# A change to a kernel

A Trainium2 kernel in raw Bass. Each change is traced through the code before it is run; then its result is given, and at the end why.

## The inputs

From the reference program:

~~~python
D_MODEL = 1024
BATCH = 1
SEQ = 512
DEPTH = 2
RMS_EPS = 1e-6
LN_EPS = 1e-5
MIX_WIDTH = D_MODEL
POOL_WIDTH = MIX_WIDTH // 2
POOL_WINDOWS = (2, 4, 8, 16)
POOL_GROUPS = len(POOL_WINDOWS)
POOL_GROUP_DIM = POOL_WIDTH // POOL_GROUPS
SSM_WIDTH = MIX_WIDTH - POOL_WIDTH
SSM_GROUP_DIM = 16
SSM_GROUPS = SSM_WIDTH // SSM_GROUP_DIM
SSM_STATE = 64
DT_MIN = 0.001
DT_MAX = 0.1
CONV_CHANNELS = D_MODEL
CONV_KERNEL = 31
N_EVEN = (DEPTH + 1) // 2
N_ODD = DEPTH // 2
HEAD_DIM = 64
D_FF = 2816
ROPE_THETA = 10000.0
NORM_EPS = 1e-6
NEG_INF = -1e30
A_HEADS = 4
A_VDIM = 2 * HEAD_DIM
A_OUT = A_HEADS * A_VDIM
A_QBLOCK = 128
A_SIZES = (2 * A_HEADS * HEAD_DIM, 2 * A_HEADS * HEAD_DIM, A_OUT)
A_COLS = sum(A_SIZES)
B_HEADS = 8
B_DIM = B_HEADS * HEAD_DIM
B_W_RANK = 64
B_A_RANK = 64
B_G_RANK = 128
B_GN_EPS = 64e-5
B_SIZES = (B_DIM, B_DIM, B_DIM, B_W_RANK, B_A_RANK, B_G_RANK)
B_COLS = sum(B_SIZES)
AB_COLS = A_COLS + B_COLS
C_HEADS = 8
C_KV_GROUPS = 2
CMP_BLOCK = 32
def setup_inputs(seed=0):
    out = dict(first_inputs(seed))
    for name, value in second_inputs(seed + 1).items():
        if name != "x":
            out[name + "_2"] = value
    return out
def setup_inputs(seed=0):
    import zlib
    import numpy as np
    out = dict(_drawn_inputs(seed))
    spreads = {}
    factors = {'ssm_a_re': 64.0,
     'conv_ln_b': 4.896,
     'ffa_norm_2': 4.165,
     'ffb_norm_2': 5.979,
     'diff_subln_2': 21.805,
     'rwkv_a0_2': 3.754,
     'rwkv_kk_2': 5.02,
     'rwkv_ka_2': 2.889,
     'rwkv_lnw_2': 33.538,
     'rwkv_lnb_2': 34.207,
     'nsa_pe_k_2': 64.0,
     'nsa_pe_v_2': 34.576,
     'mlstm_conv_b_2': 64.0,
     'mlstm_ig_b_2': 64.0,
     'mlstm_norm_2': 64.0,
     'final_norm_2': 7.474,
     'ssm_b_re': 2.973,
     'ssm_b_im': 2.998,
     'ssm_c_re': 2.967,
     'ssm_c_im': 2.964,
     'cd_w_in_2': 4.65,
     'cd_w_out_2': 3.624,
     'nsa_w1_k_2': 8.0,
     'nsa_w2_k_2': 8.0,
     'nsa_w1_v_2': 5.131,
     'nsa_w2_v_2': 3.847,
     'mlstm_conv_w_2': 8.0,
     'mlstm_fg_b_2': 8.0}
    for name, (base, spread) in spreads.items():
        noise = np.random.default_rng([zlib.crc32(name.encode()), seed]).standard_normal(out[name].shape)
        drawn = base * np.exp(spread * noise) if base else spread * noise
        out[name] = jnp.asarray(drawn.astype(out[name].dtype))
    for name, factor in factors.items():
        out[name] = (out[name] * factor).astype(out[name].dtype)
    return out
~~~

## The kernel

This version passes the check below. Parts that the changes do not touch are left out, as marked.

~~~python
from contextlib import ExitStack
import math
import numpy as np
import concourse.bass as bass
from concourse import mybir
F32 = mybir.dt.float32
FR = mybir.dt.float32r
I32 = mybir.dt.int32
ACT = mybir.ActivationFunctionType
ALU = mybir.AluOpType
AX = mybir.AxisListType.X
MUL, ADD, SUB, MAX, MIN = ALU.mult, ALU.add, ALU.subtract, ALU.max, ALU.min
P = 128
T = 512
NT = T // P
# ... lines 16 to 34 left out
CONSTS = [
    ("ident", 128), ("ones", 128), ("invpos", 64), ("mask16", 16), ("sign", 1), ("bones", 128), ("rot", 128), ("cos", 512), ("sin", 512),
    ("ccos", 31), ("csin", 31), ("negmask", 128), ("cmpmask", 4 * 32), ("cmprow", 4),
# ... lines 38 to 45 left out
class Count:
    def __init__(self, sem):
        self.sem, self.n, self.value = sem, 0, {}
    def up(self, *names, by=1):
        self.n += by
        for name in names:
            self.value[name] = self.n
        return self.sem, by
# ... lines 54 to 57 left out
    def now(self):
# ... lines 59 to 67 left out
    def wait_ge(self, sem, value):
        if value > self.met.get(sem.name, 0):
            self.met[sem.name] = value
            self.e.wait_ge(sem, value)
class Done:
    def then_inc(self, sem, by):
        return self
class Counting:
    def wait_ge(self, sem, value):
        return None
# ... lines 78 to 83 left out
    def activation(self, out, in_, func, bias=0.0, scale=1.0, accum_out=None):
        return Done()
# ... lines 86 to 109 left out
class Kernel:
    def __init__(self, nc, io, ctx):
# ... lines 112 to 122 left out
        before = (nc.sbuf_base + 31) // 32 * 32
# ... lines 124 to 127 left out
        mem = self.mem = ctx.enter_context(nc.sbuf_tensor("mem", [P, self.total], F32))
# ... lines 129 to 153 left out
        self.weights, self.first = weight_order(io)
# ... lines 155 to 163 left out
        self.P, self.V, self.A, self.G = (self.counts[n] for n in "PVAG")
# ... lines 165 to 178 left out
    def cc(self, name, i=0, n=None):
        n = dict(CONSTS)[name] if n is None else n
        return self.cst[:, CC[name] + i:CC[name] + i + n]
# ... lines 182 to 186 left out
    def take(self, w, name, emptied_by, bank=None):
        if bank is None:
            bank = self.cycle[self.at % len(self.cycle)]
            self.at += 1
        if bank in self.held:
            count, last = self.held[bank]
            w.wait_ge(*count[last])
        self.held[bank] = (emptied_by, name)
        self.bank[name] = bank
        return self.ps[:, bank, :]
# ... lines 197 to 201 left out
    def __init__(self, K, top=0):
        self.K, self.top = K, top
# ... lines 204 to 214 left out
def weight_order(io):
    out, first = [], {}
    def rows(name, which, n=1024, at=0, i=None, gpsimd=False):
# ... lines 218 to 223 left out
    first[0] = len(out)
# ... lines 225 to 228 left out
    first[1] = len(out)
# ... lines 230 to 233 left out
    def swiglu(s, n, i):
        first[s] = len(out)
# ... lines 236 to 243 left out
    first[4] = len(out)
# ... lines 245 to 251 left out
    first[7] = len(out)
# ... lines 253 to 256 left out
    nsa = [(io["nsa_w1"][kv, c], 1024, False) for kv in range(2) for c in range(4)]
# ... lines 258 to 264 left out
    return out, first
def b(ap, shape, at):
    return ap.unsqueeze(at).to_broadcast(shape)
# ... lines 268 to 276 left out
def tt(w, out, a, b, op, *names):
    w.wait_ge(*w.own.now)
    w.e.tensor_tensor(out, a, b, op).then_inc(*w.own.up(*names))
def ts(w, out, a, s0, s1, op0, op1, *names):
    w.wait_ge(*w.own.now)
    if op1 is None:
        w.e.tensor_scalar(out, a, s0, None, op0).then_inc(*w.own.up(*names))
    else:
        w.e.tensor_scalar(out, a, s0, s1, op0, op1).then_inc(*w.own.up(*names))
def stt(w, out, a, s, b, op0, op1, *names):
    w.wait_ge(*w.own.now)
    w.e.scalar_tensor_tensor(out=out, in0=a, scalar=s, in1=b, op0=op0, op1=op1).then_inc(*w.own.up(*names))
def recip(w, out, a, *names):
    w.wait_ge(*w.own.now)
    w.e.reciprocal(out, a).then_inc(*w.own.up(*names))
def copy(w, out, a, *names):
    w.wait_ge(*w.own.now)
    w.e.tensor_copy(out, a).then_inc(*w.own.up(*names))
def memset(w, out, value, *names):
    w.wait_ge(*w.own.now)
    w.e.memset(out, value).then_inc(*w.own.up(*names))
def reduce(w, out, a, op, *names):
    w.wait_ge(*w.own.now)
    w.e.tensor_reduce(out, a, AX, op).then_inc(*w.own.up(*names))
def scan(w, out, a, b, init, op0, op1, *names):
    w.wait_ge(*w.own.now)
    w.e.tensor_tensor_scan(out, a, b, init, op0, op1).then_inc(*w.own.up(*names))
def act(w, out, a, func, *names, bias=0.0, scale=1.0, accum_out=None):
    w.wait_ge(*w.own.now)
    if accum_out is None:
        w.e.activation(out, a, func, bias=bias, scale=scale).then_inc(*w.own.up(*names))
    else:
        w.e.activation(out, a, func, bias=bias, scale=scale, accum_out=accum_out).then_inc(*w.own.up(*names))
def weights_hi(K, w, upto):
    K_A = K.A
    while K.made_hi < min(upto, len(K.weights)):
        c = K.made_hi
        n = K.weights[c][1]
        w.wait_ge(*K.counts[f"raw{c % NR}"][c])
        if c >= NH:
            w.wait_ge(*K.P["w", c - NH])
        w.e.activation(K.wts[c % NH].h[:, 0:n], K.raws[c % NR][:, 0:n], ACT.Copy).then_inc(*K_A.up(("w", c)))
        K.made_hi += 1
def weights_lo(K, w, upto):
    while K.made_lo_v < min(upto, len(K.weights)):
        c = K.made_lo_v
        n, gpsimd = K.weights[c][1:]
        if not gpsimd:
            t = K.wts[c % NH].cols(0, n)
            w.wait_ge(*K.A["w", c])
            w.e.tensor_tensor(t.l, K.raws[c % NR][:, 0:n], t.hf, SUB).then_inc(*K.V.up(("w", c)))
        K.made_lo_v += 1
# ... lines 329 to 342 left out
def linear(K, w, name, n_out, kt, xs, ready, emptied_by, banks=None):
    for o in range(n_out):
        acc = K.take(w, (name, o), emptied_by, bank=banks and banks[o])
# ... lines 346 to 355 left out
def linear_tok(K, w, name, n, xs, ready, emptied_by):
    accs = [K.take(w, (name, t), emptied_by) for t in range(NT)]
    for k0 in range(0, 8, 2):
        c, ap = next_weights(K, w)
        for k in (k0, k0 + 1):
            count, event = ready(k)
            w.wait_ge(*count[event])
            for t in range(NT):
                done = mm3(w.e, accs[t][:, 0:n], xs[k].cols(t * P, P), ap.cols((k - k0) * n, n), k == 0, k == 7)
        ends = [(name, t) for t in range(NT)] if k0 == 6 else []
# ... lines 366 to 375 left out
def square_scalar(K, w, s, k, ss, sq, scale=1.0):
    if k > 2:
        w.wait_ge(*K.G["ss", s, k - 2])
    w.e.activation(sq[k % 2] if k else ss, K.x[:, k, :], ACT.Square, scale=scale).then_inc(*K.A.up(("sq", s, k)))
def square_gpsimd(K, w, s, k, ss, sq):
    if k:
        w.wait_ge(*K.A["sq", s, k])
        w.wait_ge(*K.G.now)
        w.e.tensor_tensor(ss, ss, sq[k % 2], ADD).then_inc(*K.G.up(("ss", s, k)))
def gained_scalar(K, w, s, k, gain):
    w.e.activation(K.h[k].h, K.x[:, k, :], ACT.Copy, scale=gain(k)).then_inc(*K.A.up(("h", s, k)))
# ... lines 387 to 391 left out
    acc = K.take(w, ("ms", s), K.V)
    w.wait_ge(*K.G["ss", s, 7])
    mm(w.e, acc, K.cc("ones"), ss, True, True).then_inc(*K.P.up(("ms", s)))
def norm_columns_tensor(K, w, s):
    acc = K.take(w, ("msT", s), K.V)
    for t in range(NT):
        done = mm(w.e, acc[:, t:t + 1], K.ss[:, t * P:(t + 1) * P], K.cc("ones", 0, 1), True, True)
    done.then_inc(*K.P.up(("msT", s)))
def rstd_vector(K, w, name, out, acc, scale, eps):
    w.wait_ge(*K.P[name])
    w.wait_ge(*K.V.now)
    w.e.tensor_scalar(out, acc, scale, eps, MUL, ADD).then_inc(*K.V.up(name))
    w.wait_ge(*K.V.now)
# ... lines 405 to 408 left out
def enter_vector(K, w, s, columns=False):
    weights_lo(K, w, K.first[s] + 3)
# ... lines 411 to 414 left out
def enter_scalar(K, w, s, columns=False):
    weights_hi(K, w, K.first[s] + 3)
# ... lines 417 to 419 left out
def final_tensor(K, w, s):
    acc = K.take(w, ("msT", s), K.V)
    w.wait_ge(*K.G["ss", s, 6])
    for t in range(NT):
        mm(w.e, acc[:, t:t + 1], K.ss[:, t * P:(t + 1) * P], K.cc("ones", 0, 1), t == 0, False)
    w.wait_ge(*K.A["sq", s, 7])
    for t in range(NT):
        done = mm(w.e, acc[:, t:t + 1], K.sq[1][:, t * P:(t + 1) * P], K.cc("ones", 0, 1), False, True)
    done.then_inc(*K.P.up(("msT", s)))
    acc = K.take(w, "final_factor", K.V)
    w.wait_ge(*K.V["final_spread"])
    mm(w.e, acc, K.cc("ones"), K.nb[0], True, True).then_inc(*K.P.up("final_factor"))
def final_vector(K, w, s, gain):
    rstd_vector(K, w, ("msT", s), K.rT, K.acc("msT", s)[:, 0:4], 1.0 / 1024, 1e-6)
    w.wait_ge(*K.A["rstd", ("msT", s)])
    tt(w, K.nb[0].rearrange("p (t n) -> p t n", t=NT), b(K.cc("ident"), [P, NT, P], 1), b(K.rT, [P, NT, P], 2), MUL,
# ... lines 436 to 451 left out
def out_vector(K, w, s, chunks, nxt, gain, factor=None):
# ... lines 453 to 471 left out
def out_gpsimd(K, w, s, chunks, nxt, summed=8):
# ... lines 473 to 522 left out
def even_tensor(K, w):
    E, e = K.even, w.e
# ... lines 525 to 527 left out
    for k in range(8):
        w.wait_ge(*K.A["sq", 0, k])
        for t in range(NT):
# ... lines 531 to 544 left out
        acc = K.take(w, ("InT", n), K.A, bank=3 + n % 3)
# ... lines 546 to 583 left out
    E = K.even
    acc = K.take(w, ("mixed", o), K.V, bank=4 + o)
# ... lines 586 to 589 left out
    E, e = K.even, w.e
# ... lines 591 to 601 left out
    E, e = K.even, w.e
    acc = K.take(w, ("s5", tl), K.A, bank=tl)
# ... lines 604 to 611 left out
def exp_small(w, E, out, in_, *names):
    t0, t1, t2 = E.v[6:9]
    ts(w, t0, in_, 1.0 / math.log(2.0), -126.0, MUL, MAX)
    ts(w, t0, t0, 126.0, 12582912.0, MIN, ADD)
    ts(w, t0, t0, -12582912.0, None, ADD, None)
    stt(w, t1, t0, -0.693359375, in_, MUL, ADD)
    stt(w, t1, t0, 2.12194440e-4, t1, MUL, ADD)
    ts(w, t1, t1, -0.7, 0.7, MAX, MIN)
    ts(w, t2, t1, 1.0 / 5040, None, MUL, None)
    for c in (1.0 / 720, 1.0 / 120, 1.0 / 24, 1.0 / 6, 0.5, 1.0):
        stt(w, t2, t2, c, t1, ADD, MUL)
    ts(w, E.v[12].bitcast(I32), t0, 127.0, 8388608.0, ADD, MUL)
    stt(w, out, t2, 1.0, E.v[12], ADD, MUL, *names)
def even_angles(K, w):
    E = K.even
# ... lines 627 to 631 left out
    ts(w, t0, t3, 1.0 / (2 * math.pi), 12582912.0, MUL, ADD)
    ts(w, t0, t0, -12582912.0, None, ADD, None)
    stt(w, t3, t0, -6.28125, t3, MUL, ADD)
    stt(w, t3, t0, -(2 * math.pi - 6.28125), t3, MUL, ADD)
    ts(w, t3, t3, 3.1415925, -3.1415925, MIN, MAX, "angle")
def even_factors(K, w):
    E = K.even
# ... lines 639 to 643 left out
    ts(w, nr, nr, -1.0, None, ADD, None)
# ... lines 645 to 649 left out
    recip(w, t0, t0)
# ... lines 651 to 659 left out
    E = K.even
# ... lines 661 to 675 left out
def even_inputs(K, w):
    E = K.even
# ... lines 678 to 688 left out
    ts(w, qi, qi, K.cc("sign"), -1.0, MUL, MUL)
    ts(w, pr, pr, K.cc("sign"), None, MUL, None)
    ts(w, pi, pi, -1.0, None, MUL, None)
# ... lines 692 to 703 left out
    E = K.even
# ... lines 705 to 732 left out
    E = K.even
# ... lines 734 to 749 left out
    E = K.even
    w.wait_ge(*K.P["even_u", o])
    acc, factor = positions(K.acc("even_u", o)), positions(K.rstd)
    tt(w, E.us[:, o, :].rearrange("p (j c) -> p j c", j=LC), acc, factor, MUL, ("even_u", o))
def even_z_vector(K, w, o):
    E = K.even
# ... lines 756 to 758 left out
    E = K.even
# ... lines 760 to 778 left out
def even_vector(K, w):
    E = K.even
    c = K.first[0]
# ... lines 782 to 792 left out
    tt(w, E.spread.rearrange("p (t n) -> p t n", t=NT), b(K.cc("ident"), [P, NT, P], 1), b(E.root, [P, NT, P], 2), MUL,
       "even_spread")
    w.wait_ge(*K.A["turn"])
    ts(w, E.turn, E.turn, -1.0, math.pi / 2, MUL, ADD, "quarter")
# ... lines 797 to 865 left out
    E = K.even
# ... lines 867 to 869 left out
    E = K.even
# ... lines 871 to 879 left out
    E = K.even
# ... lines 881 to 888 left out
def even_scalar(K, w):
    E, e = K.even, w.e
    c = K.first[0]
# ... lines 892 to 961 left out
    for o in range(4):
# ... lines 963 to 966 left out
        e.activation(E.gate, K.acc("even_gate", o), ACT.Sigmoid).then_inc(*K.A.up(("even_gate", o)))
# ... lines 968 to 991 left out
    E = K.even
# ... lines 993 to 997 left out
    E, e = K.even, w.e
# ... lines 999 to 1003 left out
def even_gpsimd(K, w):
    E, e = K.even, w.e
    c = K.first[0]
# ... lines 1007 to 1010 left out
    w.wait_ge(*K.G.now)
# ... lines 1012 to 1058 left out
def odd_tensor(K, w):
    E, e = K.odd, w.e
# ... lines 1061 to 1084 left out
    for t in range(NT):
# ... lines 1086 to 1088 left out
    acc = K.take(w, "ln_factor", K.V)
# ... lines 1090 to 1095 left out
    E = K.odd
    acc = K.take(w, ("taps", o), K.V)
# ... lines 1098 to 1108 left out
    E, e = K.odd, w.e
# ... lines 1110 to 1117 left out
def taps_vector(K, w, o, first, last):
    for k in range(first, last):
# ... lines 1120 to 1133 left out
def odd_vector(K, w):
    E, e = K.odd, w.e
    c = K.first[1]
# ... lines 1137 to 1165 left out
    ts(w, E.mean, K.acc("total"), 1.0 / 1024, None, MUL, None, "total")
# ... lines 1167 to 1176 left out
    tt(w, E.spread.rearrange("p (t n) -> p t n", t=NT), b(K.cc("ident"), [P, NT, P], 1), b(E.root, [P, NT, P], 2), MUL,
# ... lines 1178 to 1199 left out
def diags_scalar(K, w, o):
    E = K.odd
    for k in range(on_vector(o), 31):
        before = E.turn(o, k) - NDIAG
# ... lines 1204 to 1206 left out
        w.e.activation(d.h, K.cc("ident"), ACT.Copy, scale=E.taps.hf[:, i:i + 1]).then_inc(*K.A.up())
        w.e.activation(d.l, K.cc("ident"), ACT.Copy, scale=E.taps.lf[:, i:i + 1]).then_inc(*K.A.up(("diags", o)))
def odd_z_scalar(K, w, o):
    E = K.odd
    w.wait_ge(*K.V["odd_z", o])
    w.e.activation(E.z[:, o, :], E.z[:, o, :], ACT.Silu).then_inc(*K.A.up(("odd_z", o)))
def odd_scalar(K, w):
    E, e = K.odd, w.e
    c = K.first[1]
# ... lines 1216 to 1221 left out
    for o in range(8):
# ... lines 1223 to 1225 left out
        e.activation(E.vb[o % 2][:, 1, :], E.vb[o % 2][:, 1, :], ACT.Sigmoid).then_inc(*K.A.up(("odd_gate", o)))
# ... lines 1227 to 1244 left out
    for k in range(9):
        if k < 8:
            w.wait_ge(*K.V["ln", k])
            e.activation(E.c[:, k, :], E.c[:, k, :], ACT.Silu, bias=K.pc("ln_b", k), scale=K.pc("ln_g", k)).then_inc(
# ... lines 1249 to 1256 left out
    for o in range(8):
# ... lines 1258 to 1261 left out
        square_scalar(K, w, 3, o, K.ss, K.sq, scale=K.pc("final_norm", o))
def odd_gpsimd(K, w):
    E = K.odd
# ... lines 1265 to 1284 left out
    up = linear(K, w, ("up", s), FF, 8, K.h, h_ready, K.V)
# ... lines 1286 to 1293 left out
def between_vector(K, w):
    weights_lo(K, w, K.first[3] + 3)
    once, both = K.hidden.rstd1, K.rstd
    w.wait_ge(*K.P["ms", 2])
    ts(w, once, K.acc("ms", 2), 1.0 / 1024, 1e-6, MUL, ADD, ("ms", 2))
    ts(w, both, once, 1e-6, None, MUL, None)
    stt(w, both, K.acc("ms", 3), 1.0 / 1024, both, MUL, ADD, ("ms", 3))
    recip(w, both, both, ("inverse", ("ms", 3)))
    recip(w, once, once, ("inverse", ("ms", 2)))
    w.wait_ge(*K.A["rstd", ("ms", 3)])
def swiglu_vector(K, w, s, nxt, gain):
    c = K.first[s]
# ... lines 1306 to 1324 left out
def swiglu_scalar(K, w, s, nxt, gain):
    c = K.first[s]
# ... lines 1327 to 1338 left out
def swiglu_gpsimd(K, w, s, nxt):
# ... lines 1340 to 1346 left out
    out_gpsimd(K, w, s, lambda o: K.first[s] + 2 * FF + 3 * o + 2, nxt, 7 if nxt == 9 else 8)
NC = 16
def rope_tensor(K, w, name, o, raw, n):
    acc = K.take(w, (name, "turned", o), K.V)
# ... lines 1351 to 1374 left out
class Ab:
    def __init__(self, K):
        m = Area(K)
        self.AR = m.flat(4 * 1024).rearrange("p (a t c s) -> p a t c s", a=4, t=NT, c=2)
        at = K.area + m.top
        self.BK = m.flat(4 * 1024).rearrange("p (a t c s) -> p a t c s", a=4, t=NT, c=2)
# ... lines 1381 to 1393 left out
        self.vt = m.tiles(4)
# ... lines 1395 to 1406 left out
        sets = [self.vt[:, i, :] for i in range(4)] + [spare[:, 0:T], spare[:, T:2 * T]]
# ... lines 1408 to 1420 left out
        vt = K.mem[:, at + 8 * T:at + 12 * T]
        self.units = [AbSet(high[:, 1024 * i:1024 * i + 1024], vt[:, 256 * i:256 * i + 256],
                            spare[:, 256 * i:256 * i + 256], vt[:, 1024 + 256 * i:1280 + 256 * i],
                            K.nb[0][:, P * (3 - i):P * (4 - i)]) for i in range(4)]
        self.states = [high[:, 256 * i:256 * i + 256].rearrange("p (a v) -> p a v", a=4) for i in range(2)]
        self.sqb = vt.rearrange("p (k n) -> p k n", k=4)
# ... lines 1427 to 1463 left out
def v4(a):
    return a.rearrange("p (t s) -> p t s", t=NT)
def ab_low_tensor(K, w, a):
    E, cols = K.ab, slice(a * P, (a + 1) * P)
# ... lines 1468 to 1470 left out
        acc = K.take(w, (name, a), K.A)
        mm(w.e, acc, E.w2[r, cols], E.wa[r, :], True, True).then_inc(*K.P.up((name, a)))
def ab_heads_tensor(K, w, name, source, ready):
    acc = K.take(w, ("ms", name), K.V)
# ... lines 1475 to 1479 left out
    acc = K.take(w, (name, a), K.V)
# ... lines 1481 to 1483 left out
    acc = K.take(w, ("bonus", a), K.V)
    w.wait_ge(*K.V["rk", a])
    mm(w.e, v4(acc), K.cc("bones"), K.ab.be(a), True, True).then_inc(*K.P.up(("bonus", a)))
def ab_lower_tensor(K, w, a):
    E = K.ab
    w.wait_ge(*K.V["prepared", a])
    accs = [K.take(w, ("L", a, par), K.V, bank=6 + par) for par in range(2)]
    for t in range(NT):
# ... lines 1492 to 1495 left out
def ab_attention_tensor(K, w):
    E, e = K.ab, w.e
    w.wait_ge(*K.V["k", "rope", 3])
    for i in range(20):
# ... lines 1500 to 1517 left out
        if 3 <= i < 19:
# ... lines 1519 to 1524 left out
            for kt in range(t + 1):
                done = mm(e, ob[:, t * P:(t + 1) * P], E.vt[:, kt, hd * P:(hd + 1) * P],
# ... lines 1527 to 1538 left out
def ab_tensor(K, w):
    E, e = K.ab, w.e
# ... lines 1541 to 1560 left out
    for first, name in ((0, "q"), (4, "k")):
        for o, _ in enumerate(linear(K, w, name, 4, 8, K.h, h_ready, K.A)):
            n = first + o
# ... lines 1564 to 1581 left out
        S = E.state(c)
# ... lines 1583 to 1599 left out
        acc = K.take(w, ("mean", a), K.V)
# ... lines 1601 to 1610 left out
        acc = K.take(w, ("gate", a), K.V)
# ... lines 1612 to 1619 left out
        acc = K.take(w, ("solved", i), K.A, bank=3)
# ... lines 1621 to 1628 left out
    E, e = K.ab, w.e
    a, t, z = i // 4, i % 4, E.units[i % 4]
    acc = K.take(w, ("turn", i), K.A, bank=0)
# ... lines 1632 to 1676 left out
    E = K.ab
# ... lines 1678 to 1688 left out
    E = K.ab
# ... lines 1690 to 1698 left out
def ab_lower_vector(K, w, a):
    E = K.ab
    w.wait_ge(*K.P["L", a])
    both = K.ps[:, 6:8, 0:128].rearrange("p r (t s) -> p r t s", t=NT)
# ... lines 1703 to 1705 left out
    E = K.ab
# ... lines 1707 to 1732 left out
    E = K.ab
# ... lines 1734 to 1745 left out
def ab_attention_vector(K, w):
    E = K.ab
    for i in range(17):
        if i < 16:
# ... lines 1750 to 1755 left out
            w.wait_ge(*K.V.now)
            w.e.tensor_reduce(st[:, 0:2], both[:, :, 0:n], AX, MAX, negate=True).then_inc(*K.V.up(("max", i)))
        if i:
# ... lines 1759 to 1762 left out
            recip(w, st[:, 4:6], st[:, 2:4])
# ... lines 1764 to 1767 left out
def ab_project_vector(K, w, n):
    E = K.ab
    if n < 14:
        weights_lo(K, w, K.first[4] + n + 3)
# ... lines 1772 to 1781 left out
def ab_vector(K, w):
    E = K.ab
    c = K.first[4]
    enter_vector(K, w, 4, columns=True)
    ts(w, E.mu1, K.pc("mu", 0, 14), -1.0, 1.0, MUL, ADD)
    ts(w, E.ka1, K.pc("ka", 0, 4), -1.0, 1.0, MUL, ADD)
    ts(w, E.sub, K.pc("subln"), 1.0 - LAM0, None, MUL, None, "columns")
    lam = E.lam
    for n in range(14):
# ... lines 1791 to 1797 left out
        if n == 7:
            w.wait_ge(*K.A["lam"])
            tt(w, lam[:, 4:5], lam[:, 3:4], lam[:, 2:3], SUB)
            ts(w, lam[:, 5:6], lam[:, 4:5], -LAM0, None, ADD, None)
# ... lines 1802 to 1812 left out
    for o in range(8):
# ... lines 1814 to 1829 left out
        if o == 4:
            tt(w, E.cos, K.cc("cos"), K.rstd, MUL)
            tt(w, E.sin, K.cc("sin"), K.rstd, MUL)
            w.wait_ge(*K.V.now)
# ... lines 1834 to 1841 left out
    for i in range(19):
# ... lines 1843 to 1852 left out
        if i == 2:
            w.wait_ge(*K.P["ms", "subln"])
            ts(w, E.rs[0:4, :], K.acc("ms", "subln")[0:4, :], 1.0 / 128, 1e-6, MUL, ADD, ("ms", "subln"))
        if 4 <= i < 8:
            part = E.rs[0:4, P * (i - 4):P * (i - 3)]
            recip(w, part, part, ("inverse", ("ms", "subln")))
# ... lines 1859 to 1900 left out
def ab_out_a_vector(K, w, o):
    weights_lo(K, w, K.first[4] + 26 + o + 4)
# ... lines 1903 to 1905 left out
    E = K.ab
# ... lines 1907 to 1909 left out
    E = K.ab
# ... lines 1911 to 1914 left out
    E = K.ab
# ... lines 1916 to 1921 left out
    E, z, u = K.ab, K.ab.units[i % 4], 8 * (i // 4) + i % 4
# ... lines 1923 to 1931 left out
    E = K.ab
# ... lines 1933 to 1938 left out
def ab_attention_scalar(K, w):
    E, e = K.ab, w.e
    for i in range(20):
# ... lines 1942 to 1948 left out
        if i < 16:
# ... lines 1950 to 1953 left out
            for c in range(2):
                e.activation(E.pr[(2 * i + c) % 6][:, 0:n], E.scores(K, i)[:, c, 0:n], ACT.Exp, bias=st[:, c:c + 1],
                             accum_out=st[:, 2 + c:3 + c]).then_inc(*K.A.up(("score", i, c)))
        if 1 <= i < 17:
# ... lines 1958 to 1960 left out
            e.activation(E.dg[(i - 1) % 3], K.cc("ident"), ACT.Copy, scale=E.st[(i - 1) % 4][:, 4:5]).then_inc(
# ... lines 1962 to 1969 left out
def ab_rates_scalar(K, w, a):
    E = K.ab
# ... lines 1972 to 1974 left out
    w.e.activation(E.sets[a % 2][0], K.acc("decay", a), ACT.Sigmoid, bias=K.pc("w0", a)).then_inc(
        *K.A.up(("decay", a)))
    w.wait_ge(*K.P["rate", a])
    w.e.activation(E.aa[:, a, :], K.acc("rate", a), ACT.Sigmoid, bias=K.pc("a0", a)).then_inc(*K.A.up(("rate", a)))
    w.wait_ge(*K.P["ms", "kk"])
    w.wait_ge(*K.A.now)
    w.e.activation(E.be(a), v4(E.aa[:, a, :]), ACT.Identity, bias=E.ka1[:, a:a + 1], scale=K.pc("ka", a)).then_inc(
        *K.A.up(("rates", a)))
def ab_decays_scalar(K, w, a):
    E, e = K.ab, w.e
    sg, s2, s3 = E.sets[a % 2]
    w.wait_ge(*K.V["sums", a])
    e.activation(s3, s3, ACT.Exp, scale=-DECAY).then_inc(*K.A.up())
    e.activation(sg, s2, ACT.Exp, scale=DECAY).then_inc(*K.A.up())
    w.wait_ge(*K.A.now)
    e.activation(s2, s2, ACT.Exp, scale=-DECAY).then_inc(*K.A.up(("decays", a)))
    w.wait_ge(*K.A.now)
# ... lines 1992 to 2000 left out
def ab_scalar(K, w):
    E, e = K.ab, w.e
    c = K.first[4]
    enter_scalar(K, w, 4, columns=True)
# ... lines 2005 to 2007 left out
    for n in range(14):
# ... lines 2009 to 2011 left out
        e.activation(E.shifted(j), v4(E.raw[n % 2][:, 1:T + 1]), ACT.Copy, scale=E.mu1[:, j:j + 1]).then_inc(
            *K.A.up(("own", n)))
        if 2 <= n < 6:
            a = n - 2
            w.wait_ge(*K.V["mixed_in", a])
            e.activation(E.al(a), E.ka(a), ACT.Copy, scale=K.pc("kk", a)).then_inc(*K.A.up())
            w.wait_ge(*K.A.now)
            e.activation(E.be(a), E.al(a), ACT.Square).then_inc(*K.A.up(("kk2", a)))
        if n == 4:
            w.wait_ge(*K.V["lam"])
            e.activation(E.lam[:, 2:4], E.lam[:, 0:2], ACT.Exp).then_inc(*K.A.up("lam"))
        if n == 6:
# ... lines 2024 to 2026 left out
            e.activation(E.gl, E.gl, ACT.Sigmoid).then_inc(*K.A.up("gl"))
# ... lines 2028 to 2048 left out
    for t in range(4):
        w.wait_ge(*K.P["av", t])
        e.activation(E.vt[:, t, :], K.acc("av", t), ACT.Copy, scale=K.rT[:, t:t + 1]).then_inc(*K.A.up(("av", t)))
# ... lines 2052 to 2078 left out
def rwkv_scalar(K, w, i):
    E, e = K.ab, w.e
# ... lines 2081 to 2084 left out
    if 1 <= i < 18:
        w.wait_ge(*K.P["solved", i])
        acc = K.acc("solved", i)
        if i >= 2:
            e.activation(E.units[(i - 2) % 4].uw, acc[:, 0:256], ACT.Copy, scale=-1.0).then_inc(
# ... lines 2090 to 2102 left out
    E = K.ab
# ... lines 2104 to 2109 left out
def ab_gpsimd(K, w):
    E, e = K.ab, w.e
# ... lines 2112 to 2114 left out
    S = K.counts["shuffle"]
# ... lines 2116 to 2148 left out
    out_gpsimd(K, w, 4, lambda o: K.first[4] + 34 + o, 5)
STEPS = [(hd, br, t) for hd in range(4) for br in range(2) for t in (3, 0, 2, 1)]
class Cd:
    def __init__(self, K):
# ... lines 2153 to 2167 left out
        self.kv, self.vk = (self.q[:, 2 + k, :] for k in range(2)), (self.kk[:, k, :] for k in range(2))
        self.kv, self.vk = list(self.kv), list(self.vk)
        self.vt = m.flat(NT * 280).rearrange("p (t c) -> p t c", t=NT)
# ... lines 2171 to 2184 left out
        self.gt = m.flat(NT * 24).rearrange("p (t c) -> p t c", t=NT)
# ... lines 2186 to 2195 left out
    def gates(self, t, hd, br):
        return self.gt.rearrange("p t (g c) -> p t g c", g=2)[:, t, :, 3 * hd + br]
# ... lines 2198 to 2203 left out
def cd_tensor(K, w):
    E, e = K.cd, w.e
# ... lines 2206 to 2215 left out
                *K.P.up("F0"))
    for o in linear(K, w, "og", 4, 8, K.h, h_ready, K.V):
        if o == 1:
            acc = K.take(w, "cT", K.V)
            w.wait_ge(*K.V["C0"])
            for t in range(NT):
                done = tr(K, e, acc[:, 4 * t:4 * t + 4], E.C0[:, t * P:(t + 1) * P])
            done.then_inc(*K.P.up("cT"))
    linear_tok(K, w, "dv", T, K.h, h_ready, K.A)
    for _ in linear(K, w, "blocks", 2, 8, K.h, h_ready, K.V):
        pass
    cq = linear(K, w, "cq", 4, 8, K.h, h_ready, K.A)
    ck = linear(K, w, "ck", 2, 8, K.h, h_ready, K.A)
    for i in range(8):
        if i < 4:
            next(cq)
        elif i < 6:
            next(ck)
        elif i == 6:
            linear_tok(K, w, "cv", 280, K.h, h_ready, K.A)
        if i == 4:
            compress_turn_tensor(K, w, 0)
        compress_tensor(K, w, i // 4, i % 4)
    mlstm_tensor(K, w)
    nsa_tensor(K, w)
    K.ring(0, 1, 2, 3, 4, 5, 6, 7)
    out_tensor(K, w, 7, E.y2, 8, lambda k: (K.V, ("cd_y2", k)))
def compress_tensor(K, w, kv, n):
    E = K.cd
    acc = K.take(w, ("cx", kv), K.A, bank=6 + kv) if n == 0 else K.acc("cx", kv)
    c, ap = next_weights(K, w)
    w.wait_ge(*K.V["CX", kv])
    for j in range(4):
        x = E.CX[kv].cols(64 * (4 * n + j), 64)
        done = mm3(w.e, acc[0:64, 0:256], x, ap.cols(j * 256, 256), n == 0 and j == 0, n == 3 and j == 3)
# ... lines 2251 to 2257 stand in the diff
    done.then_inc(*K.P.up(("cxT", kv)))
def compressed_tensor(K, w, part):
    E, e = K.cd, w.e
    if part == 0:
        w.wait_ge(*K.landed("nsa_w2"))
        w.wait_ge(*K.A["gelu", 3])
        acc = K.take(w, "vcm", K.A, bank=6)
        for g in range(2):
            for o in range(2):
                done = mm(e, acc[32 * g:32 * g + 31, 64 * g:64 * g + 64], E.hidn[:, 2 + o, 31 * g:31 * g + 31],
                          E.w2[:, 2 + o, :], o == 0, o == 1)
        done.then_inc(*K.P.up("vcm"))
    elif part == 1:
        acc = K.take(w, ("kcm", 0), K.A, bank=6)
        for g in range(2):
            for o in range(2):
                done = mm(e, acc[64 * g:64 * g + 64, 0:31], E.w2[:, o, :], E.hidn[:, o, 31 * g:31 * g + 31], o == 0,
                          o == 1)
        done.then_inc(*K.P.up(("kcm", 0)))
    else:
        K.ring(6)
# ... lines 2279 to 2285 stand in the diff
            both = pair_of(K, j)
            for c in range(2):
                r = slice(64 * c, 64 * c + 64)
# ... lines 2289 to 2294 stand in the diff
            if u == 0:
                ad = K.take(w, "ad", K.A, bank=7)
            w.wait_ge(*K.V["e1", u])
            for c in range(2):
                hd = 2 * p + c
                e1 = E.es[u % 3][:, c, s * P:T]
                an = K.take(w, ("an", hd), K.V, bank=4 + hd % 3) if s == 0 else K.acc("an", hd)
                mm(e, an[:, s * P:T], E.dv[:, s, hd * P:(hd + 1) * P], e1, s == 0, s == 3)
# ... lines 2303 to 2310 stand in the diff
        w.wait_ge(*K.A["sq", hd])
        done = mm(w.e, acc[0:4, :], K.cc("quarters", 4 * hd, 4), K.cd.sq[hd], hd == 0, hd == 3)
    done.then_inc(*K.P.up("n2"))
def nsa_tensor(K, w):
    E, e = K.cd, w.e
    for i in range(35):
        if i == 1:
            mlstm_sums_tensor(K, w)
        if i < 32:
            hd, br, t = STEPS[i]
            both = pair_of(K, turn_of(i))
            n = (t + 1) * P
            for g in range(2):
                r = slice(64 * g, 64 * g + 64)
                K.take(w, ("nscore", i, g), K.A, bank=2 * (turn_of(i) % 2) + g)
                done = mm(e, both[:, g, 0:n], E.q[r, hd, t * P:n], E.kk[r, br, 0:n], True, True)
            done.then_inc(*K.P.up(("nscore", i)))
        for q in range(4):
            if i == first_of(q):
                acc = K.take(w, ("cscore", q), K.V, bank=7 - q % 2)
                w.wait_ge(*K.V["kcd"])
                for t in range(NT):
                    done = mm(e, acc[:, 64 * t:64 * t + 64], E.q[:, q, t * P:(t + 1) * P], E.kcd, True, True)
                done.then_inc(*K.P.up(("cscore", q)))
            if i == first_of(q) + 3:
                acc = K.take(w, ("cpt", q), K.A, bank=7 - q % 2)
                w.wait_ge(*K.V["cpr", q])
                for t in range(NT):
                    done = tr(K, e, acc[0:64, t * P:(t + 1) * P],
                              E.pc[q % 2][:, 2 * t:2 * t + 2, :].rearrange("p u n -> p (u n)"))
                done.then_inc(*K.P.up(("cpt", q)))
        if 2 <= i < 34:
            u = i - 2
            hd, br, t = STEPS[u]
            for g in range(2):
                acc = K.take(w, ("npt", u, g), K.A, bank=4 + g)
# ... lines 2347 to 2350 left out
        if i >= 3:
# ... lines 2352 to 2359 left out
            for kt in range(t + 1):
                for g in range(2):
                    at = 128 * br + 64 * g
                    done = mm(e, ob[64 * g:64 * g + 64, t * P:(t + 1) * P], E.vt[:, kt, at:at + 64],
                              E.pt[u % 2][:, g, kt * P:(kt + 1) * P], u % 8 == 0 and kt == 0, br == 1 and kt == t)
            done.then_inc(*K.P.up(("npv", u), *([("oc", hd)] if u % 8 == 7 else [])))
def cd_vector(K, w):
    E = K.cd
    c = K.first[7]
    enter_vector(K, w, 7, columns=True)
# ... lines 2370 to 2373 left out
    ts(w, gr[0:36, :], gr[0:36, :], K.pc("gate_b")[0:36, :], None, ADD, None, "gates_d")
# ... lines 2375 to 2377 left out
    for o in range(4):
# ... lines 2379 to 2386 left out
        ts(w, s1, r[:, 0:T], K.pc("mconv_w", 4 * o), K.pc("mconv_b", o), MUL, ADD)
        for k in range(1, 4):
            stt(w, s1, r[:, k:k + T], K.pc("mconv_w", 4 * o + k), s1, MUL, ADD, ("conved", o))
        if o == 0:
            w.wait_ge(*K.A["softplus"])
            ts(w, E.lf, gr[32:36, :], 0.0, None, MIN, None)
# ... lines 2393 to 2395 left out
            w.wait_ge(*K.P["F0"])
            copy(w, F0, K.acc("F0")[0:4, :], "F0")
            tt(w, C0, gr[0:4, :], F0, SUB, "C0")
            scan(w, G0, one[0:4, :].to_broadcast([4, T]), C0, 0.0, MUL, MAX)
    tt(w, F0, F0, G0, ADD)
    ts(w, F0, F0, -1.0, 85.0, MUL, MIN)
    ts(w, F0, F0, -85.0, None, MAX, None)
    ts(w, G0, G0, -1.0, None, MUL, None, "G0")
    for o in range(4):
        weights_lo(K, w, c + 5 + o + 3)
        w.wait_ge(*K.P["og", o])
        tt(w, E.og[:, o, :], K.acc("og", o), K.rstd, MUL, ("og", o))
        if o == 2:
            w.wait_ge(*K.P["cT"])
            copy(w, E.cT, K.acc("cT")[:, 0:16], "cT")
    for t in range(4):
        weights_lo(K, w, c + 9 + t + 3)
    w.wait_ge(*K.A["qk", 3])
    for o in range(2):
        ts(w, E.qk[:, o, :], E.qk[:, o, :], 0.125, None, MUL, None)
    stt(w, E.cos, K.cc("cos"), 0.125, K.rstd, MUL, MUL)
    stt(w, E.sin, K.cc("sin"), 0.125, K.rstd, MUL, MUL)
    for o in range(2):
        weights_lo(K, w, c + 13 + o + 3)
        w.wait_ge(*K.P["blocks", o])
        w.e.tensor_tensor(E.kv[o], K.acc("blocks", o), K.rstd, MUL).then_inc(*K.V.up(("blocks", o)))
    for o in range(6):
        weights_lo(K, w, c + 15 + 2 * o + 3)
        if o < 2:
            z = (E.KCX, E.VCX)[o]
            w.wait_ge(*K.A["CX", o])
            tt(w, E.CX[o].l, z.rearrange("p j n -> p (j n)"), E.CX[o].hf, SUB, ("CX", o))
        if o == 5:
            compress_vector(K, w, 0)
            cd_keys_vector(K, w)
        if o:
# ... lines 2432 to 2442 stand in the diff
    out_vector(K, w, 7, lambda o: c + 33 + o, 8, lambda k: K.pc("ffb_norm", 8 + k))
def cd_keys_vector(K, w):
    E = K.cd
    ts(w, E.cos, E.cos, 8.0, None, MUL, None)
    ts(w, E.sin, E.sin, 8.0, None, MUL, None)
    w.wait_ge(*K.V.now)
def cd_rope_vector(K, w, o):
    E = K.cd
    name, dst = ("cq", E.q[:, o, :]) if o < 4 else ("ck", E.kk[:, o - 4, :])
    turned_vector(K, w, name, o % 4, dst, *E.rope[o % 2], o % 2, E.cos, E.sin)
def compress_vector(K, w, kv):
    E = K.cd
    w.wait_ge(*K.P["cxT", kv])
    copy(w, E.pb[:, 2 * kv:2 * kv + 2], K.acc("cxT", kv)[:, 62:127:64], ("pb", 2 * kv), ("pb", 2 * kv + 1))
def mlstm_vector(K, w):
    E = K.cd
    for j in range(9):
        if j < 8:
            p, s = j // 4, j % 4
            if j > 2:
                w.wait_ge(*K.P["e1", j - 3])
# ... lines 2464 to 2469 stand in the diff
            mlstm_head_vector(K, w, 0)
        if j:
            s = (j - 1) % 4
            e1 = E.es[(j - 1) % 3][:, :, s * P:T]
            w.wait_ge(*K.A["e1", j - 1])
# ... lines 2475 to 2481 stand in the diff
                r = slice(64 * g, 64 * g + 64)
# ... lines 2483 to 2488 stand in the diff
    E = K.cd
    w.wait_ge(*K.A["sq", hd])
    stt(w, E.og[:, hd, :], K.acc("an", hd), K.pc("mnorm", hd), E.og[:, hd, :], MUL, MUL, ("an", hd))
def mlstm_rows_vector(K, w, part):
    E = K.cd
    a = E.gr[0:4, :]
    if part == 0:
        w.wait_ge(*K.A["bound"])
        w.wait_ge(*K.A["ad"])
        tt(w, a, a, E.F0, MAX)
        ts(w, a, a, 1e18, 1e-15, MIN, MAX, "greater")
    elif part == 1:
        w.wait_ge(*K.A["greater2"])
        w.wait_ge(*K.P["n2"])
        stt(w, a, K.acc("n2")[0:4, :], 1.0 / 128, a, MUL, ADD, "n2")
    else:
        w.wait_ge(*K.A["root"])
        half = a[:, 256 * (part - 2):256 * (part - 1)]
        w.e.reciprocal(half, half).then_inc(*K.V.up("factors"))
def mlstm_out_vector(K, w, p, part):
    E = K.cd
    if part == 0:
        w.wait_ge(*K.landed("factor_spread"))
        og = E.og[:, 2 * p:2 * p + 2, :]
        tt(w, og, og, E.qk[:, 2 * p:2 * p + 2, :], MUL, ("F", 2 * p), ("F", 2 * p + 1))
    else:
        for hd in (2 * p, 2 * p + 1):
            w.wait_ge(*K.A["cd_y2", hd])
            tt(w, E.y2[hd].l, E.og[:, hd, :], E.y2[hd].hf, SUB, ("cd_y2", hd))
def nsa_vector(K, w):
    E = K.cd
    for i in range(33):
        if i < 32:
            hd, br, t = STEPS[i]
            n = (t + 1) * P
            both, st = pair_of(K, turn_of(i)), E.st[i % 4]
# ... lines 2525 to 2527 left out
            w.wait_ge(*K.V.now)
# ... lines 2529 to 2554 left out
def compressed_scores_vector(K, w, q):
    E = K.cd
    s4 = K.acc("cscore", q)[:, 0:256].rearrange("p (t g n) -> p t g n", t=NT, g=2)
# ... lines 2558 to 2560 left out
    tt(w, s4, s4, b(K.cc("cmpmask").rearrange("p (t n) -> p t n", t=NT), [P, NT, 2, 32], 2), ADD)
    w.wait_ge(*K.V.now)
    w.e.tensor_reduce(low, s3, AX, MAX, negate=True).then_inc(*K.V.up())
    tt(w, E.pc[q % 2], s3, b(low, [P, 8, 32], 2), ADD, ("cscore", q))
def compressed_probs_vector(K, w, q):
    E = K.cd
# ... lines 2567 to 2569 left out
    recip(w, f, sums)
    f2 = f.rearrange("p (t g) -> p t g", g=2)
    tt(w, f2, f2, E.gates(slice(0, NT), q, 0), MUL)
    tt(w, pc, pc, b(f, [P, 8, 32], 2), MUL, ("cpr", q))
def cd_scalar(K, w):
    E, e = K.cd, w.e
    c = K.first[7]
# ... lines 2577 to 2579 left out
    enter_scalar(K, w, 7, columns=True)
    weights_hi(K, w, c + 4)
    g1 = E.gr[32:36, :]
    w.wait_ge(*K.V["gates_d"])
    act(w, E.sp, g1, ACT.Abs)
    act(w, E.sp, E.sp, ACT.Exp, scale=-1.0)
    act(w, E.sp, E.sp, ACT.Ln, "softplus", bias=1.0)
    for o in range(4):
        weights_hi(K, w, c + 1 + o + 3)
        w.wait_ge(*K.V["conved", o])
        e.activation(E.qk[:, o, :], E.s1, ACT.Silu).then_inc(*K.A.up(("qk", o)))
    for o in range(4):
        weights_hi(K, w, c + 5 + o + 3)
        w.wait_ge(*K.V["og", o])
        e.activation(E.og[:, o, :], E.og[:, o, :], ACT.Sigmoid).then_inc(*K.A.up(("og", o)))
    for t in range(4):
        weights_hi(K, w, c + 9 + t + 3)
    for t in range(4):
        w.wait_ge(*K.P["dv", t])
        e.activation(E.dv[:, t, :], K.acc("dv", t), ACT.Copy, scale=K.rT[:, t:t + 1]).then_inc(*K.A.up(("dv", t)))
    for o in range(2):
        weights_hi(K, w, c + 13 + o + 3)
    for o in range(6):
        weights_hi(K, w, c + 15 + 2 * o + 3)
        if o < 2:
            z = (E.KCX, E.VCX)[o]
            w.wait_ge(*K.G["blocks", o])
            e.activation(E.CX[o].h, z.rearrange("p j n -> p (j n)"), ACT.Copy).then_inc(*K.A.up(("CX", o)))
        if o == 4:
            compress_rows_scalar(K, w, 0)
        if o == 5:
            compress_scalar(K, w, 0)
        name = "cq" if o < 4 else "ck"
        if o > 1:
            w.wait_ge(*K.V["cq" if o < 6 else "ck", "rope", o - 2])
        rope_scalar(K, w, name, o % 4, E.rope[o % 2][0], T)
        weights_hi(K, w, c + 15 + 2 * o + 4)
    for t in range(4):
        weights_hi(K, w, c + 27 + t + 3)
# ... lines 2619 to 2627 stand in the diff
    nsa_scalar(K, w)
    out_scalar(K, w, 7, lambda o: c + 33 + o, 8, lambda k: K.pc("ffb_norm", 8 + k))
def compress_rows_scalar(K, w, kv):
    w.wait_ge(*K.P["cx", kv])
    w.e.activation(K.cd.hidr[0:64, kv, :], K.acc("cx", kv)[0:64, 0:256], ACT.Copy).then_inc(*K.A.up(("cx", kv)))
def compress_scalar(K, w, kv):
    E = K.cd
    for o in range(2):
        i = 2 * kv + o
        w.wait_ge(*K.V["pb", i])
        w.e.activation(E.hidn[:, i, :], K.acc("cxT", kv)[:, 64 * o:64 * o + 62], ACT.Gelu_apprx_tanh,
# ... lines 2639 to 2645 stand in the diff
        if j > 2:
            w.wait_ge(*K.P["e1", j - 3])
        if j < 3:
            w.wait_ge(*K.landed("gate_spread"))
        for c in range(2):
            hd = 2 * p + c
            e1 = E.es[j % 3][:, c, :]
            if s < 3:
                e.activation(e1[:, s * P + P:T], E.gm[hd][:, s * P + P:T], ACT.Exp,
                             bias=E.cT[:, 4 * s + hd:4 * s + hd + 1]).then_inc(*K.A.up())
        for c in range(2):
            diagonal = E.es[j % 3][:, c, s * P:s * P + P]
            w.wait_ge(*K.V["diagonal", j, c])
# ... lines 2659 to 2674 stand in the diff
def mlstm_squares_scalar(K, w, p):
    E = K.cd
    for hd in (2 * p, 2 * p + 1):
        w.wait_ge(*K.P["an", hd])
        w.e.activation(E.sq[hd], K.acc("an", hd), ACT.Square).then_inc(*K.A.up(("sq", hd)))
def mlstm_out_scalar(K, w, p):
    E = K.cd
    for hd in (2 * p, 2 * p + 1):
        w.wait_ge(*K.V["F", hd])
        w.e.activation(E.y2[hd].h, E.og[:, hd, :], ACT.Copy).then_inc(*K.A.up(("cd_y2", hd)))
def nsa_scalar(K, w):
    E, e = K.cd, w.e
    a = E.gr[0:4, :]
    for i in range(34):
        if i >= 2:
            u = i - 2
            n = (STEPS[u][2] + 1) * P
            w.wait_ge(*K.P["npt", u])
            if u > 1:
                w.wait_ge(*K.P["npv", u - 2])
            e.activation(E.pt[u % 2][:, :, 0:n], K.ps[:, 4:6, 0:n], ACT.Copy).then_inc(
                *K.A.up(("npt", u, 0), ("npt", u, 1)))
        if i < 32:
            hd, br, t = STEPS[i]
            n, st = (t + 1) * P, E.st[i % 4]
            if i > 2:
                w.wait_ge(*K.P["npt", i - 3])
            w.wait_ge(*K.V["nmax", i])
            for g in range(2):
                e.activation(E.pr[i % 3][:, g, 0:n], pair_of(K, turn_of(i))[:, g, 0:n], ACT.Exp, bias=st[:, g:g + 1],
                             accum_out=st[:, 2 + g:3 + g]).then_inc(*K.A.up(("nscore", i, g)))
        if i == 2:
            w.wait_ge(*K.V["greater"])
            e.activation(a, a, ACT.Square, scale=1e-3).then_inc(*K.A.up("greater2"))
        for q in range(4):
            if i == first_of(q):
                pc = E.pc[q % 2]
                w.wait_ge(*K.V["cscore", q])
                e.activation(pc, pc, ACT.Exp).then_inc(*K.A.up(("cexp", q)))
# ... lines 2714 to 2732 left out
def cd_gpsimd(K, w):
    E = K.cd
# ... lines 2735 to 2758 left out
    out_gpsimd(K, w, 7, lambda o: K.first[7] + 33 + o, 8)
def blocks_gpsimd(K, w, o):
    E, e = K.cd, w.e
# ... lines 2762 to 2764 left out
    for half in range(2):
        e.dma_start(E.vk[o][64 * half:64 * half + 64, :], E.kv[o][64 - 64 * half:128 - 64 * half, :]).then_inc(
            *landed.up("landed", by=16))
    for other in range(2):
        if other:
            w.wait_ge(*landed["landed"])
        src = (E.kv, E.vk)[other][o].rearrange("p (n s) -> p s n", s=16)
# ... lines 2772 to 2844 left out
        K = Kernel(nc, io, ctx)
# ... lines 2846 to 2854 left out
def _constants():
# ... lines 2856 to 2884 left out
    put("cmprow", (t.T >= 31))
# ... lines 2886 to 3002 left out
~~~

## The check

Each version is built for the chip and then run in the instruction-level simulator with its race detector on. The run must end, and the outputs must be finite and agree with the reference within bounds. A version can fail by a data race, a semaphore race, a deadlock, NaN or inf, wrong values, a read of memory that it has not written, or a refusal by the build. The simulator fills memory that was never written with NaN and refuses most reads of bytes that still belong to an earlier tile.

## Change 1, to the kernel above

~~~diff
--- before.py
+++ after.py
@@ -2251,7 +2251,7 @@
     done.then_inc(*K.P.up(("w", c), *([("cx", kv)] if n == 3 else [])))
 def compress_turn_tensor(K, w, kv):
     E = K.cd
-    acc = K.take(w, ("cxT", kv), K.A, bank=6 + kv)
+    acc = K.take(w, ("cxT", kv), K.A, bank=6)
     for o in range(2):
         done = mm(w.e, acc[:, 64 * o:64 * o + 64], E.hidr[0:64, kv, o * P:(o + 1) * P], K.cc("ident", 0, 64)[0:64, :],
                   True, True)
@@ -2279,7 +2279,6 @@
         rope_tensor(K, w, "kcm", 0, E.rope[0][0], 31)
 def mlstm_tensor(K, w):
     E, e = K.cd, w.e
-    compress_turn_tensor(K, w, 1)
     for j in range(10):
         if j < 8:
             p, s = j // 4, j % 4
@@ -2289,6 +2288,8 @@
                 K.take(w, ("ms_score", j, c), K.V, bank=2 * (j % 2) + c)
                 done = mm(e, both[:, c, s * P:T], E.qk[r, 2 + p, s * P:s * P + P], E.qk[r, p, s * P:T], True, True)
             done.then_inc(*K.P.up(("ms_score", j)))
+        if j == 1:
+            compress_turn_tensor(K, w, 1)
         if j >= 2:
             u = j - 2
             p, s = u // 4, u % 4
@@ -2303,8 +2304,8 @@
                 done = mm(e, ad[0:4, s * P:T], K.cc("quarters", 4 * hd, 4), e1, u == 0 and c == 0, hd == 3 and s == 3)
             done.then_inc(*K.P.up(("e1", u), *([("an", 2 * p), ("an", 2 * p + 1)] if s == 3 else []),
                                   *(["ad"] if u == 7 else [])))
-        if 1 <= j < 4:
-            compressed_tensor(K, w, j - 1)
+        if 3 <= j < 6:
+            compressed_tensor(K, w, j - 3)
 def mlstm_sums_tensor(K, w):
     acc = K.take(w, "n2", K.V, bank=7)
     for hd in range(4):
@@ -2432,11 +2433,7 @@
             cd_rope_vector(K, w, o - 1)
         weights_lo(K, w, c + 15 + 2 * o + 4)
     cd_rope_vector(K, w, 5)
-    weights_lo(K, w, c + 35)
-    w.wait_ge(*K.A["gates_c"])
-    seen = E.gt.rearrange("p t (h r) -> p t h r", r=3)[:, :, :, 0]
-    tt(w, seen, seen, b(K.cc("cmprow"), [P, NT, 8], 2), MUL)
-    compress_vector(K, w, 1)
+    weights_lo(K, w, c + 33)
     mlstm_vector(K, w)
     weights_lo(K, w, c + 37)
     nsa_vector(K, w)
@@ -2464,6 +2461,7 @@
             for c in range(2):
                 hd = 2 * p + c
                 w.wait_ge(*K.landed("gate_spread"))
+                w.wait_ge(*K.P["cv", 3])
                 stt(w, E.es[j % 3][:, c, s * P:s * P + P], E.gm[hd][:, s * P:s * P + P],
                     E.cT[:, 4 * s + hd:4 * s + hd + 1], K.cc("causal"), ADD, ADD, ("diagonal", j, c))
         if j == 6:
@@ -2475,7 +2473,15 @@
             w.wait_ge(*K.P["ms_score", j - 1])
             tt(w, e1, e1, pair_of(K, j - 1)[:, :, s * P:T], MUL, ("e1", j - 1), ("ms_score", j - 1, 0),
                ("ms_score", j - 1, 1))
-        if j == 3:
+        if j == 1:
+            compress_vector(K, w, 1)
+        if j == 2:
+            w.wait_ge(*K.A["gates_c"])
+            ts(w, E.gt, E.gt, 1.0, 3e38, ADD, MIN)
+            recip(w, E.gt, E.gt)
+            seen = E.gt.rearrange("p t (h r) -> p t h r", r=3)[:, :, :, 0]
+            tt(w, seen, seen, b(K.cc("cmprow"), [P, NT, 8], 2), MUL)
+        if j == 5:
             rope_vector(K, w, "kcm", 0, E.kcm, E.rope[0], 31, K.cc("ccos"), K.cc("csin"))
             w.wait_ge(*K.G["vcm_zeros"])
             for g in range(2):
@@ -2483,6 +2489,8 @@
                 copy(w, E.kcd[r, 32 * g:32 * g + 31], E.kcm[r, :], "kcd")
         if j == 6:
             mlstm_head_vector(K, w, 1)
+        if j == 6 or j == 7:
+            weights_lo(K, w, K.first[7] + 28 + j)
     mlstm_head_vector(K, w, 2)
     mlstm_head_vector(K, w, 3)
 def mlstm_head_vector(K, w, hd):
@@ -2619,9 +2627,6 @@
     for t in range(4):
         w.wait_ge(*K.P["cv", t])
         e.activation(E.vt[:, t, :], K.acc("cv", t)[:, 0:280], ACT.Copy, scale=K.rT[:, t:t + 1]).then_inc(*K.A.up(("cv", t)))
-    w.wait_ge(*K.A.now)
-    e.activation(E.gt, E.vt[:, :, 256:280], ACT.Sigmoid).then_inc(*K.A.up("gates_c"))
-    weights_hi(K, w, c + 35)
     compress_rows_scalar(K, w, 1)
     mlstm_scalar(K, w)
     weights_hi(K, w, c + 37)
@@ -2639,7 +2644,7 @@
                        bias=E.pb[:, i:i + 1]).then_inc(*K.A.up(("gelu", i), ("cxT", kv)))
 def mlstm_scalar(K, w):
     E, e = K.cd, w.e
-    compress_scalar(K, w, 1)
+    c5 = K.first[7] + 34
     w.wait_ge(*K.V["cT"])
     for j in range(8):
         p, s = j // 4, j % 4
@@ -2659,16 +2664,22 @@
             e.activation(diagonal, diagonal, ACT.Exp).then_inc(*K.A.up(("e1", j)))
         if j == 0:
             e.activation(E.F0, E.F0, ACT.Exp).then_inc(*K.A.up("bound"))
-        if j == 1:
+            w.wait_ge(*K.A["cv", 3])
+            e.activation(E.gt, E.vt[:, :, 256:280], ACT.Exp, scale=-1.0).then_inc(*K.A.up("gates_c"))
+        if j == 2:
+            compress_scalar(K, w, 1)
+        if j == 3:
             w.wait_ge(*K.P["vcm"])
             w.wait_ge(*K.G["vcm_zeros"])
             for g in range(2):
                 r, n = slice(32 * g, 32 * g + 31), slice(64 * g, 64 * g + 64)
                 e.activation(E.vcm[r, n], K.acc("vcm")[r, n], ACT.Copy).then_inc(*K.A.up("vcm"))
-        if j == 2:
+        if j == 4:
             rope_scalar(K, w, "kcm", 0, E.rope[0][0], 31)
         if j == 5:
             mlstm_squares_scalar(K, w, 0)
+        if j == 5 or j == 6:
+            weights_hi(K, w, c5 + j - 5)
     mlstm_squares_scalar(K, w, 1)
     w.wait_ge(*K.P["ad"])
     e.activation(E.gr[0:4, :], K.acc("ad")[0:4, :], ACT.Abs).then_inc(*K.A.up("ad"))
~~~

### Trace

1. The diff, hunk by hunk:
 - `compress_turn_tensor`: the `cxT` accumulator moves from bank `6 + kv` to bank 6. This changes only kv = 1 (7 becomes 6).
 - `mlstm_tensor`: `compress_turn_tensor(K, w, 1)` moves from before the loop to j == 1, after the `ms_score` matmuls. The `compressed_tensor` parts move from j = 1..3 to j = 3..5.
 - `cd_vector`: `weights_lo` is bounded at c + 33 instead of c + 35. The gate masking and `compress_vector(K, w, 1)` leave.
 - `mlstm_vector`: adds a wait on `K.P["cv", 3]`, `compress_vector` at j == 1, gate arithmetic on `E.gt` at j == 2, the kcm rope at j == 5, and weights at j = 6, 7.
 - `cd_scalar`: the Sigmoid on `E.gt` and one `weights_hi` leave.
 - `mlstm_scalar`: adds Exp into `E.gt` at j == 0, `compress_scalar(1)` at j == 2, vcm at j == 3, kcm rope at j == 4, and weights at j = 5, 6.

2. Weights. ScalarE at j = 5 and 6 calls `weights_hi` with `c5 + j - 5`, that is first + 34 and first + 35. VectorE at j = 6 and 7 calls `weights_lo` with first + 28 + j, also first + 34 and first + 35. Each `lo` waits on `K.A["w", c]`. The bounds agree, and both engines later continue to c + 37. This closes.

3. Gates. ScalarE writes `E.gt = exp(-x)` after `w.wait_ge(*K.A["cv", 3])` and raises `gates_c`. VectorE at j == 2 waits on `gates_c`, applies add 1 and min 3e38, then the reciprocal, and then the `cmprow` multiply. The result is 1/(1+exp(-x)), the sigmoid, with a guard for overflow. The helpers `ts`, `recip` and `tt` each wait on `w.own.now`, which orders the chain on one engine. The operands are fp32 in SBUF and legal for VectorE. `compressed_probs_vector`, which uses `E.gates`, comes later on the same engine. This closes.

4. Does the later placement of vcm and kcm make a cycle?
 - TensorE issues turn 1 at j = 1. VectorE takes `P["cxT", 1]` at the end of its j = 1 and raises `pb` 2 and 3. ScalarE runs the two gelus at j = 2.
 - TensorE at j = 3 first does u = 1, whose `e1` VectorE makes at its j = 2. It then waits on `A["gelu", 3]`, which ScalarE reaches at j = 2. ScalarE at j = 3 waits on `P["vcm"]`.
 - Part 1 at j = 4 takes bank 6 after `A["vcm"]`, ScalarE's j = 3. ScalarE's rope at j = 4 feeds TensorE's j = 5, and VectorE ropes at its j = 5.
 - At u = 4 (TensorE j = 6), `an` for hd = 2 takes bank 4 + 2 = 6, held by the kcm turn that VectorE empties at j = 5. Every wait points backwards, so no cycle shows.

5. The bank change. `take` issues a wait only for the previous holder of that bank: `count, last = self.held[bank]` and `w.wait_ge(*count[last])`. For kv = 1 the history before the change was: `("cx", 1)` in bank 7, emptied by `K.A`, then `cxT` in bank 7. That take therefore waited on `K.A["cx", 1]`.
 After the change, bank 6 was held by `("cx", 0)` and then by `("cxT", 0)`. The take for `("cxT", 1)` now waits on `K.A["cxT", 0]`, raised by `compress_scalar(K, w, 0)`.

6. What did the lost wait guard? The body of `compress_turn_tensor` reads `E.hidr[0:64, kv, o * P:(o + 1) * P]` as a matmul operand and contains no wait besides the take. The writer is ScalarE: `w.e.activation(K.cd.hidr[0:64, kv, :], K.acc("cx", kv)[0:64, 0:256], ACT.Copy).then_inc(*K.A.up(("cx", kv)))`. The event `("cx", 1)` was thus both the bank release and the only direct data-ready wait for `hidr[:, 1, :]`. For kv = 0 bank 6 still carries `("cx", 0)`, so that call keeps its order.

7. Can another wait on TensorE cover it before turn 1? `K.A` is a single count, so any later value would do. ScalarE's order is: the six ropes with `compress_scalar(0)` at o == 5, the weights up to c + 33, `("cv", 0..3)`, and only then `compress_rows_scalar(K, w, 1)`. Every A event up to `("cv", 3)` has a lower value than `("cx", 1)`.
 TensorE at j = 0 takes banks 0 and 1, and at j = 1 banks 2 and 3. Whoever held these banks was an earlier product (ck, cv), because `ms_score` reuses bank 0 only at j = 2. Their A events precede `("cx", 1)`.
 `if j >= 2` with its `V["e1", u]` wait lies below the new call and is skipped at j = 1.

8. Could a VectorE event carry the order transitively? Earlier holders emptied by `K.V` end with `("blocks", 1)`, before `cd_rope_vector(K, w, 5)`, which precedes `mlstm_vector`. The following `weights_lo(K, w, c + 33)` waits at most on `A["w", c + 32]`, made before the cv activations. No printed VectorE line before the turn waits on `("cx", 1)`; `compress_vector(K, w, 1)` waits on the turn itself. GpSimd's lines are partly left out, but no printed TensorE wait in the interval names it.

9. First trips with this order: TensorE finishes `compress_tensor` i = 7, which raises `P["cx", 1]`, issues four score matmuls for j = 0 and 1, then waits for `("cxT", 0)`, already past, and reads `hidr[:, 1, :]`. ScalarE, started by `P["cx", 1]`, must still copy the 256 columns. The Trainium skill's overview page says engines run in parallel and synchronise only through semaphores, and that unsynchronised access to the same memory is a hazard. The read and the write are unordered.

10. Bank 7: `ad` now takes it behind `("cx", 1)`, at u = 0 (j = 2), so that event is first waited for one trip after the turn has read. `ad` itself is safe; the earlier read is not helped.

11. Weighing. Weights, gates and the loop order close. The bank change removes the wait that ordered the ScalarE write of `hidr[:, 1, :]` before the TensorE read, and no printed line restores it. The missing order holds on every schedule, so the race detector should report it; stale or unwritten data would be a consequence. The forecast is a data race.

Verdict before the run: it fails with a data race (chance of passing: 6 in 100).

### Result

The version failed with a data race.

~~~text
RaceCondition: Single-core race (core 0)
WRITE(mem) without proper synchronization with prior op READ(mem) which is PE instruction #9707, but this WRITE is only synchronized with PE instructions through #9702.
Prior Instruction I-11478 :  PE Matmult out=[dt.float32@ps_set+3072:[[4096, 128], [1, 64]]] in=[dt.float32@cst_set:[[4231, 64], [1, 64]], dt.float32@mem_set+46791:[[48008, 64], [1, 128]]] start_tensor_calc=True stop_tensor_calc=True tile_size=(64, 128) tile_position=(0, 0) 
Current Instruction I-20640 : ACT Activation wait:S[tensor_sums]>=583 out=[dt.float32@mem_set+46791:[[48008, 64], [1, 256]]] in=[dt.float32@ps_set+3584:[[4096, 64], [1, 256]], 0, 1, 0] func=ActivationFunctionType.Copy  update:S[scalar_out]++1
~~~

## Trying a fix

Steps 5 to 7 found this. PE #9707 reads mem_set+46791, `hidr[:, 1, :]`, into bank 6 (ps_set+3072); I-20640 copies bank 7 (ps_set+3584) there, ordered only through PE #9702. The turn needs its own wait on `K.A["cx", kv]`, independent of its bank.

~~~diff
--- before.py
+++ after.py
@@ -2253,4 +2253,5 @@
     E = K.cd
     acc = K.take(w, ("cxT", kv), K.A, bank=6)
+    w.wait_ge(*K.A["cx", kv])
     for o in range(2):
         done = mm(w.e, acc[:, 64 * o:64 * o + 64], E.hidr[0:64, kv, o * P:(o + 1) * P], K.cc("ident", 0, 64)[0:64, :],
~~~

Both turns now follow the ScalarE copy of their `hidr` rows, while bank 6 and the later placement stay. The copy waits on `P["cx", 1]` and the cv products, all issued before the turn, so no cycle arises; no event is added. The remaining risk is a second fault from the moved gate, vcm or kcm work, or from memory shared through left-out layout lines, which the first race hid. The printed waits look complete. Chance of passing: 86 in 100.

The patched version passed the check.

The run confirms that the missing order was that of `hidr[:, 1, :]`; the patched version was not run on a chip. The patch cures the fault. For kv = 0 the bank already implied the wait, and `wait_ge` skips a value already met. It gives up only the unsafe overlap of turn 1 with the copy, and no part of the change. The wait could also stand before the call at j == 1.

## Why change 1 failed

The deciding rule is that `take` orders banks, not operands; it comes from the code. Before the change, `bank=6 + kv` made the kv = 1 call wait on `K.A["cx", 1]`, and that release happened to protect the operand too. The Trainium skill's overview calls unsynced concurrent access to the same memory a real hazard. A chip could therefore transpose bytes not yet copied (not run).

The trace in hindsight. The forecast was right. Steps 5 and 6 decided it. Step 9's order, four score matmuls and then the turn, agrees with the gap from #9702 to #9707. One wording in step 1 is loose: it lists the kcm rope, the vcm copy and `compress_scalar(K, w, 1)` as added, but the diff only moves them (the VectorE kcm rope from j == 3 to j == 5). The forecast does not rest on it.

Steps 7 and 8 rested partly on left-out lines: the earlier holders of banks 0 to 3 and the GpSimd code. The result settles that no wait there ordered the pair. Step 3's order of the gate users also leans on a call that is left out. The patched version adds one wait and changes nothing else, so its run supports the closings in steps 2, 3 and 4 in the simulator.

To carry over. When an accumulator moves to another bank, list every event that the old bank's release wait implied. Check whether one of them was also the only order between accesses to some other memory, as here between the write of the matmul's SBUF operand and its read.
